# A change to a kernel

A Trainium2 kernel in Tile. Each change is traced through the code before it is run; then its result is given, and at the end why.

## The reference

~~~python
import numpy as np
def setup_inputs():
    m, k, n = 4096, 4096, 4096
    return {
        "a": np.random.randn(m, k).astype(np.float32),
        "b": np.random.randn(k, n).astype(np.float32),
        "alpha": np.float32(0.01),
    }
def reference(a: np.ndarray, b: np.ndarray, alpha: np.float32) -> np.ndarray:
    x = np.matmul(a, b)
    return np.where(x > 0, x, alpha * x)
import numpy as _np_drawn
_drawn = setup_inputs
def setup_inputs():
    _np_drawn.random.seed(242238721)
    return _drawn()
~~~

## The kernel

This version passes the check below.

~~~python
from contextlib import ExitStack
import concourse.bass as bass
import concourse.tile as tile
from concourse import mybir
from concourse._compat import with_exitstack
from concourse.masks import make_identity
P = 128
DT = mybir.dt.float16
BF16 = mybir.dt.bfloat16
FP32 = mybir.dt.float32
U32 = mybir.dt.uint32
SQUARE = mybir.ActivationFunctionType.Square
I32 = mybir.dt.int32
ADD = mybir.AluOpType.add
SUB = mybir.AluOpType.subtract
MULT = mybir.AluOpType.mult
MAX = mybir.AluOpType.max
MIN = mybir.AluOpType.min
LE = mybir.AluOpType.is_le
GE = mybir.AluOpType.is_ge
X = mybir.AxisListType.X
XY = mybir.AxisListType.XY
KC = 8
KW = KC * P
KU = 4
RUNS = [2, 1]
NT = 512
MT = 4
RM = MT * P
TURNS = [[0], [0, 1], [1, 2, 3], [2, 3]]
CACHED = 2
LAST = 1
EVEN = 4.0
GREATEST = 1e7
LEAST = 1.0
@with_exitstack
def kernel_body(
    ctx: ExitStack,
    tc: tile.TileContext,
    a: bass.AP,
    b: bass.AP,
    alpha,
    out: bass.AP,
):
    nc = tc.nc
    M, K = a.shape
    K2, N = b.shape
    assert K == K2 == KU * KW
    alpha = float(alpha)
    G = M // (2 * RM)
    J = N // (2 * NT)
    small_pool = ctx.enter_context(tc.tile_pool(name="small", bufs=1))
    a_pool = ctx.enter_context(tc.tile_pool(name="ablk", bufs=2))
    x_pool = ctx.enter_context(tc.tile_pool(name="x", bufs=3))
    b_pool = ctx.enter_context(tc.tile_pool(name="bblk", bufs=2))
    a16_pool = ctx.enter_context(tc.tile_pool(name="a16", bufs=3))
    c_pool = ctx.enter_context(tc.tile_pool(name="c", bufs=2))
    dram_pool = ctx.enter_context(tc.tile_pool(name="kept", bufs=1, space=bass.MemoryType.DRAM))
    psum_pool = ctx.enter_context(tc.tile_pool(name="psum", bufs=1, space=bass.MemoryType.PSUM))
    ident = small_pool.tile([P, P], DT, name="ident")
    make_identity(nc, ident)
    ctx.enter_context(tc.manual_schedule())
    w = small_pool.tile([P, NT], DT, name="w")
    nc.vector.memset(w, 0.0)
    x = small_pool.tile([P, 8], FP32, name="x")
    nc.vector.memset(x, 0.0)
    b_two = [x_pool.tile([P, KC // 2, 2 * NT], FP32, name="b_in", tag="x") for _ in range(2)]
    b_in = [b_two[c // 4][:, c % 4, :] for c in range(KC)]
    a_in = x_pool.tile([P, MT, KW], FP32, name="a_in", tag="x")
    per = KC // RUNS[0]
    src = b[:per * P, :2 * NT].rearrange("(p c) n -> p c n", p=P)
    half = per * P // 2
    nc.sync.dma_start(a_in[:, 0, :half], a[:P, :half])
    nc.scalar.dma_start(a_in[:, 0, half:2 * half], a[:P, half:2 * half])
    nc.scalar.dma_start(b_in[0][:, :NT], src[:, 0, :NT])
    nc.sync.dma_start(b_in[0][:, NT:], src[:, 0, NT:])
    nc.scalar.activation(x, x, SQUARE)
    wp = psum_pool.tile([P, NT], FP32, name="wp", tag="ps3")
    for _ in range(11):
        nc.tensor.matmul(wp, w[:, :P], w, start=True, stop=True)
    at = {}
    bt = {}
    def new_a(g, h, u):
        if (g, h, u) not in at:
            tag = f"a{h + 1}{u // 2 + 1}"
            at[g, h, u] = a_pool.tile([P, KC // 2, RM, 2], DT, name=tag, tag=tag)
        return at[g, h, u]
    def new_b(j, u, nt):
        if (j, u, nt) not in bt:
            tag = f"b{u // 2 + 1}{nt + 1}"
            bt[j, u, nt] = b_pool.tile([P, KC, NT], DT, name=tag, tag=tag)
        return bt[j, u, nt]
    def load_a(row, k0, kw, tiles, to, dt=DT):
        kc = kw // P
        held = []
        def fetch():
            a16 = a16_pool.tile([P, 4 * tiles, kw // 4], dt, name="a16")
            for q in range(4):
                src = a[row:row + tiles * P, k0 + q * kw // 4:k0 + (q + 1) * kw // 4]
                nc.gpsimd.dma_start(a16[32 * q:32 * q + 32], src.rearrange("(g i) w -> i g w", i=32))
            held.append(a16)
        def turn(t0=0, t1=tiles):
            parts = to(t0, t1)
            n = kc // 2 // len(parts)
            src = (held[0][:, 4 * t0:4 * t1, :].rearrange("p g w -> p (g w)").bitcast(U32)
                   .rearrange("p (g j c) -> p g c j", j=32, c=kc // 2))
            for i, part in enumerate(parts):
                nc.vector.transpose(
                    part.rearrange("p c m e -> p c (m e)").bitcast(U32)
                    .rearrange("p c (g i) -> p g c i", i=32),
                    src[:, :, i * n:(i + 1) * n, :],
                )
        turn.held = held
        return fetch, turn
    def pieces_a(g, h, u, urgent=False):
        if u >= 2 or g:
            return [whole_half(g, h, mt, u // 2) for mt in range(MT) if u % 2 == 0]
        tiles = 2 * RUNS[u]
        kw = KW // RUNS[u]
        def piece(mt, tiles, r):
            def to(t0, t1):
                rows = slice((mt + t0) * P, (mt + t1) * P)
                return [new_a(g, h, u)[:, r * kw // P // 2:(r + 1) * kw // P // 2, rows, :]]
            row = ((g * 2 + h) * MT + mt) * P
            return load_a(row, u * KW + r * kw, kw, tiles, to)
        pieces = [piece(mt, tiles, r) for mt in range(0, MT, tiles) for r in range(RUNS[u])]
        if urgent:
            pieces[:1] = [piece(mt, 2, 0) for mt in range(0, MT, 2)]
        return pieces
    def whole_half(g, h, mt, half):
        def to(t0, t1):
            rows = slice((mt + t0) * P, (mt + t1) * P)
            return [new_a(g, h, 2 * half + k)[:, :, rows, :] for k in range(2)]
        return load_a(((g * 2 + h) * MT + mt) * P, half * 2 * KW, 2 * KW, 1, to)
    def rows_of(mat, u, c, wide, whole):
        if u >= 2 or whole:
            per = 2 * KC
            k0 = u // 2 * 2 * KW
            c += u % 2 * KC
        else:
            per = KC // RUNS[u]
            k0 = u * KW + c // per * per * P
        return mat[k0:k0 + per * P, :].rearrange("(p c) n -> p c n", p=P)[:, c % per:c % per + wide, :]
    def b_rows(j, u, c, wide, nt=None, whole=False):
        n0 = j * 2 * NT + (nt or 0) * NT
        return rows_of(b[:, n0:n0 + (2 * NT if nt is None else NT)], u, c, wide, whole)
    def load_b(j, u, c, wide, nt):
        nc.gpsimd.dma_start(new_b(j, u, nt)[:, c:c + wide, :], b_rows(j, u, c, wide, nt))
    def place(g, h, mt, j, nt):
        row = ((g * 2 + h) * MT + mt) * P
        col = (j * 2 + nt) * NT
        return out[row:row + P, col:col + NT]
    def plain(t):
        return t.rearrange("p c m e -> p (c m e)").rearrange("p (c m) -> p c m", c=KC)
    def a_cols(t, c, mt, is_plain=False):
        rows = slice(mt * P, (mt + 1) * P)
        return plain(t)[:, c, rows] if is_plain else t[:, c // 2, rows, c % 2]
    def new_bank(i):
        return psum_pool.tile([P, NT], FP32, name="ps", tag=f"ps{i}")
    stats = small_pool.tile([P, 3, 2, 16], FP32, name="stats")
    nc.gpsimd.memset(stats[:, 0], 0.0)
    nc.gpsimd.memset(stats[:, 1], 3e38)
    nc.gpsimd.memset(stats[:, 2], 0.0)
    class Measure:
        def __init__(self, which, parts, pairs, room=None):
            self.which, self.parts, self.pairs, self.room = which, parts, pairs, room
            self.held = []
        def place(self, n):
            if self.room is not None:
                return self.room[:, n]
            return a16_pool.tile([P, 2048], BF16, name="sq", tag="a16")
        def square(self, n):
            to = self.place(n)
            nc.scalar.activation(to, self.parts[n], SQUARE)
            self.held.append(to)
        def begin(self):
            for n in range(3):
                self.square(n)
        def end(self):
            total, *more = self.held
            nc.vector.tensor_add(total, total, more[0])
            self.square(3)
            nc.vector.tensor_add(total, total, more[1])
            nc.vector.tensor_add(total, total, self.held[3])
            fold(self.which, total, self.place(2), self.pairs)
    def fold(which, total, turned, pairs, weight=1.0):
        n = 1024
        nc.vector.tensor_add(total[:, :n], total[:, :n], total[:, n:2 * n])
        if not pairs:
            n = 512
            nc.vector.tensor_add(total[:, :n], total[:, :n], total[:, n:2 * n])
        nc.vector.transpose(turned[:, :n].bitcast(U32), total[:, :n].bitcast(U32))
        r = small_pool.tile([P, 16], FP32, name="r")
        if pairs:
            nc.vector.tensor_reduce(r, turned[:, :n].rearrange("p (b k) -> p b k", k=64), axis=X, op=ADD)
        else:
            nc.vector.tensor_reduce(
                r.rearrange("p (b e) -> p b e", e=2),
                turned[:, :n].rearrange("p (b k e) -> p b e k", k=32, e=2), axis=X, op=ADD)
        if weight != 1.0:
            nc.vector.tensor_scalar(r, r, weight, None, op0=MULT)
        for n, op in enumerate((MAX, MIN, ADD)):
            nc.vector.tensor_tensor(stats[:, n, which], stats[:, n, which], r, op)
    class MeasureFirst(Measure):
        def end(self):
            for pairs, n in ((False, 0), (True, 2)):
                if n:
                    self.square(3)
                total = self.held[n]
                nc.vector.tensor_add(total, total, self.held[n + 1])
                fold(self.which, total, self.held[n + 1], pairs, 2.0)
    def halves(t):
        t = t.rearrange("p x y -> p (x y)") if len(t.shape) == 3 else t.rearrange("p c m e -> p (c m e)")
        return [t[:, :2048], t[:, 2048:]]
    def mm(ps, h, u, mt, nt, c, first, last):
        nc.tensor.matmul(
            ps, a_cols(at[0, h, u], c, mt, (h, u) == (0, 0)), bt[0, u, nt][:, c, :],
            start=first, stop=last,
        )
    steps = [
        (t // 2, t % 2, u, i == 0, i == len(turn) - 1)
        for t, turn in enumerate(TURNS)
        for i, u in enumerate(turn)
    ]
    fetches = []
    turns = []
    new = []
    seen = {0}
    for i, (_, h, u, _, _) in enumerate(steps):
        made = pieces_a(0, h, u, i == 1) if i else []
        more = []
        if u not in seen:
            more = [lambda u=u, c=c, nt=nt: load_b(0, u, c, 2, nt)
                    for c in range(0, KC, 2) for nt in range(2)]
        seen.add(u)
        new.append(bool(more))
        brought = [fetch for fetch, _ in made]
        ahead_of_a = 2 if i == 4 else 0
        fetches.append(brought[:3] + more[:ahead_of_a] + brought[3:] + more[ahead_of_a:])
        turns.append([turn for _, turn in made])
    part = {}
    stores = []
    def leaky(t):
        nc.vector.scalar_tensor_tensor(t, t, alpha, t, op0=MULT, op1=MAX if alpha <= 1 else MIN)
    def spill(t, h, mt, banks):
        for nt in range(2):
            kept = part[h][:, mt, nt * NT:(nt + 1) * NT]
            if t == 0:
                if nt:
                    nc.vector.tensor_copy(kept, banks[mt, nt])
                else:
                    nc.scalar.copy(kept, banks[mt, nt])
            else:
                nc.vector.tensor_add(kept, banks[mt, nt], kept)
    def leave_first(h, mt):
        kept = part[h][:, mt, :]
        leaky(kept)
        row = (h * MT + mt) * P
        if h == 0:
            nc.sync.dma_start(out[row:row + P, :2 * NT], kept)
        else:
            stores.append((out[row:row + P, :2 * NT], kept))
    runs = RUNS[0]
    rw = per * P
    a_rounded = a_pool.tile([P, MT, KW], DT, name="a_rounded", tag="a22")
    order = [("b", 0), ("a", 0, 0, 1), ("a", 1, 0, 1), ("a", 2, 0, 1), ("a", 3, 0, 1)]
    order += [("b", 1), ("b", 2), ("a", 0, 1, 2), ("b", 3), ("a", 2, 1, 1), ("a", 3, 1, 1)]
    order += [("b", c) for c in range(4, KC)]
    for what, i, *more in order:
        if what == "a":
            r, tiles = more
            k = slice(r * rw, (r + 1) * rw)
            src = a[i * P:(i + tiles) * P, k].rearrange("(t p) k -> p t k", p=P)
            if (i, r) != (0, 0):
                nc.sync.dma_start(a_in[:, i:i + tiles, k], src)
        elif i:
            nc.sync.dma_start(b_in[i], b_rows(0, 0, i, 1)[:, 0, :])
    a0 = new_a(0, 0, 0)
    both = []
    def round_a(i, r, tiles):
        k = slice(r * rw, (r + 1) * rw)
        nc.vector.tensor_copy(a_rounded[:, i:i + tiles, k], a_in[:, i:i + tiles, k])
    def turn_a(i, r, tiles):
        k = slice(r * rw, (r + 1) * rw)
        shared = r and tiles == 1
        if shared and i == MT - 1:
            turned = both.pop()
        else:
            tag = "ps7" if r else f"ps{4 + i}"
            turned = psum_pool.tile([P, per, 2 if r else 1, P], DT, name="turned", tag=tag)
        if shared and i < MT - 1:
            both.append(turned)
        cols = a_rounded[:, :, k].rearrange("m t (p c) -> m t c p", c=per)
        for t in range(tiles):
            slot = i - (MT - 2) if shared else t
            for c in range(per):
                nc.tensor.transpose(turned[:, c, slot, :], cols[:, i + t, c, :], ident)
        if both:
            return
        first = MT - 2 if shared else i
        to = plain(a0)[:, r * per:(r + 1) * per, first * P:(i + tiles) * P]
        turned = turned.rearrange("p c t m -> p c (t m)")
        copy = nc.vector.tensor_copy if r else nc.scalar.copy
        copy(to, turned)
    def round_b(i):
        for nt, copy in ((0, nc.scalar.copy), (1, nc.vector.tensor_copy)):
            copy(new_b(0, 0, nt)[:, i, :], b_in[i][:, nt * NT:(nt + 1) * NT])
    there = {"a": [], "b": []}
    waiting = []
    late = []
    banks = {}
    open_bank = {"late": False}
    def mm0(mt, c, nt, stop=False):
        if (mt, nt) == (MT - 1, 1) and not open_bank["late"]:
            late.append(c)
            return
        started = (mt, nt) in banks
        if not started:
            banks[mt, nt] = new_bank(2 * mt + nt)
        mm(banks[mt, nt], 0, 0, mt, nt, c, not started, stop)
    def work(keep=0):
        now = waiting[:len(waiting) - keep]
        del waiting[:len(now)]
        for nt in range(2):
            for mt, c in now:
                mm0(mt, c, nt)
    def ahead(n):
        return next(m for m in range(len(order) - n) if order[n + 1 + m][0] == "b")
    round_a(*order[1][1:])
    for n, (what, i, *more) in enumerate(order):
        if what == "a":
            r, tiles = more
            if n > 1:
                round_a(i, r, tiles)
            turn_a(i, r, tiles)
            work(2 if r and ahead(n) else 0)
            there["a"] += [(i + t, r) for t in range(tiles)]
            waiting += [(i + t, c) for t in range(tiles) for c in there["b"] if c // per == r]
        else:
            round_b(i)
            work()
            there["b"].append(i)
            waiting += [(mt, i) for mt, r in there["a"] if i // per == r]
            if n < len(order) - 1:
                work(2 if ahead(n) else 1)
        if (what, i) == ("b", 3):
            nc.gpsimd.tensor_copy(x[:, :1], new_b(0, 0, 0)[:, 3, :1])
        if (what, i) == ("a", MT - 1) and more[0]:
            open_bank["late"] = True
            for c in late:
                mm0(MT - 1, c, 1)
    room = x_pool.tile([P, 4, KC // 2 * RM], BF16, name="room", tag="x")
    part[0] = x_pool.tile([P, MT, 2 * NT], FP32, name="part", tag="x")
    for fetch in fetches[1]:
        fetch()
    for nt in range(2):
        for mt, c in waiting:
            mm0(mt, c, nt, stop=c == KC - 1)
    turns[1][0](0, 1)
    for mt in range(MT):
        spill(0, 0, mt, banks)
        if mt == 0:
            turns[1][0](1, 2)
    turns[1][1]()
    turns[1][2]()
    for fetch in fetches[2]:
        fetch()
    for i in range(1, len(steps)):
        t, h, u, first, last = steps[i]
        head = 0 if not new[i] else KC // 2 if last else KC
        groups = [([(mt, c) for c in range(head) for mt in range(MT)], None)]
        if i == 4:
            groups[0][0].sort(key=lambda x: (x[1] // 2, x[0] == MT - 1))
        if i == 1:
            head = KC // RUNS[u]
            groups = [([(mt, c) for mt in range(MT) for c in range(head)], None)]
        groups += [([(mt, c) for c in range(head, KC)], mt if last else None) for mt in range(MT)]
        following = turns[i + 1] if i + 1 < len(steps) else []
        where = [0, 3] if len(following) < 4 else range(4)
        if i > 1 and i + 1 < len(steps):
            for fetch in fetches[i + 1]:
                fetch()
        if i == 5:
            for u, nt in ((u, nt) for u in range(2) for nt in range(2)):
                for c in range(0, KC, 4):
                    load_b(1, u, c, 4, nt)
        t, h, u, first, last = steps[i]
        if first:
            banks = {(mt, nt): new_bank(2 * mt + nt) for mt in range(MT) for nt in range(2)}
            if h not in part:
                part[h] = x_pool.tile([P, MT, 2 * NT], FP32, name="part", tag="x")
        for g, (todo, leaves) in enumerate(groups):
            for mt, c in todo:
                for nt in range(2):
                    mm(banks[mt, nt], h, u, mt, nt, c, first and c == 0, last and c == KC - 1)
            if i == 5 and g > 1:
                spill(t, h, leaves, banks)
            for piece, turn in enumerate(following):
                if where[piece] == g:
                    turn()
            if leaves is not None and (i != 5 or g == 1):
                spill(t, h, leaves, banks)
            if leaves is not None and t and i != 5:
                leave_first(h, leaves)
        if i == 5:
            for mt in range(MT):
                leave_first(h, mt)
        if i == 5:
            first_measure = Measure(0, halves(at[0, 1, 0]) + halves(at[0, 1, 1]), True, room)
            first_measure.begin()
        if i == 6:
            first_measure.end()
    kept = dram_pool.tile([2, KU * KW, NT], DT, name="kept")
    kept_t = {name: dram_pool.tile([2, P, KC * NT], DT, name=f"kept_{name}") for name in ("t3", "t2")}
    kept_last = dram_pool.tile([2, 2, P, KC * NT], DT, name="kept_last")
    regions = [(0, j) for j in range(1, J)]
    regions += [(g, j) for g in range(1, G) for j in ([2, 0, 3, 1] if g < G - 1 else [2, 0, 1, 3])]
    def fetch_b(i, quads, ks):
        if i >= len(regions):
            return
        for half, nt in quads:
            for k in ks:
                fetch_unit(i, 2 * half + k, nt)
    def move_t(name, t, k, out, queue=nc.sync):
        ends = kept_t[name][k], t.rearrange("p c n -> p (c n)")
        queue.dma_start(*(ends if out else ends[::-1]))
    def fetch_unit(i, u, nt):
        g, j = regions[i]
        half = u // 2
        t = b_pool.tile([P, KC, NT], DT, name="b", tag=f"b{half + 1}{nt + 1}")
        have_b[i, u, nt] = t
        if g > 1 and j == CACHED and (half, nt) == (0, 1):
            move_t("t3", t, u, False)
        elif g and j == CACHED:
            nc.sync.dma_start(t, rows_of(kept[nt], u, 0, KC, True))
        elif g and j == LAST and half:
            nc.sync.dma_start(t.rearrange("p c n -> p (c n)"), kept_last[u - 2, nt])
        else:
            for c in range(0, KC, 4):
                nc.gpsimd.dma_start(t[:, c:c + 4, :], b_rows(j, u, c, 4, nt, g > 0))
            if j == CACHED:
                wide = KC // (RUNS + [1, 1])[u]
                for c in range(0, KC, wide):
                    nc.sync.dma_start(rows_of(kept[nt], u, c, wide, False), t[:, c:c + wide, :])
    have_b = {(0, u, nt): bt[1, u, nt] for u in range(2) for nt in range(2)}
    s = {}
    whole_s = {}
    first_a = at[0, 0, 0]
    def flat(t):
        if t is first_a:
            return plain(t).rearrange("p (c e) m -> p c m e", e=2)
        return t.rearrange("p c m e -> p (c m e)")
    def like(t, other):
        return t if other is first_a else t.rearrange("p c m e -> p (c m e)")
    def a_sum(to, x0, x1, op):
        if x0 is first_a or x1 is first_a:
            f = lambda t: flat(t) if t is first_a else t
        else:
            f = flat
        nc.vector.tensor_tensor(f(to), f(x0), f(x1), op)
    def new_s(g, name):
        t = whole_s[g, name] = x_pool.tile([P, 2, KC // 2, RM, 2], DT, name=name, tag="x")
        for k in range(2):
            s[g, name, k] = t[:, k]
        return t
    def sum_a(g, name):
        blk = lambda h, half, k: at[g, h, 2 * half + k]
        if name != "s3" and (g, name, 0) not in s:
            new_s(g, name)
        for k in range(2):
            if name == "s1":
                a_sum(s[g, "s1", k], blk(1, 0, k), blk(1, 1, k), ADD)
            elif name == "s2":
                a_sum(s[g, "s2", k], s[g, "s1", k], blk(0, 0, k), SUB)
            elif name == "s3":
                s[g, "s3", k] = blk(1, 0, k)
                a_sum(s[g, "s3", k], blk(0, 0, k), blk(1, 0, k), SUB)
            else:
                a_sum(s[g, "s4", k], blk(0, 1, k), s[g, "s2", k], SUB)
    def operand(g, name, k):
        if name[0] == "s":
            return s[g, name, k]
        return at[g, int(name[1]) - 1, 2 * (int(name[2]) - 1) + k]
    def b_sum(to, x0, x1, op):
        f = lambda t: t.rearrange("p c n -> p (c n)")
        nc.vector.tensor_tensor(f(to), f(x0), f(x1), op)
    def measure(i, which, x, y):
        if which:
            tiles = [have_b[i, 2 * x + k, y] for k in ((1, 0) if regions[i][0] else (0, 1))]
        else:
            tiles = [at[regions[i][0], x, 2 * y + k] for k in range(2)]
        parts = halves(tiles[0]) + halves(tiles[1])
        if tiles[0] is first_a:
            return MeasureFirst(which, parts, None)
        return Measure(which, parts, not which)
    junk = small_pool.tile([P, NT], BF16, name="junk")
    rows_made = []
    def square_rows(piece, n, to):
        for q in range(4):
            nc.scalar.activation(junk, piece[:, q, :], SQUARE, accum_out=to[:, 4 * n + q:4 * n + q + 1])
    def note_rows(but=0):
        while len(rows_made) > but:
            r = rows_made.pop(0)
            for n, op in enumerate((MAX, MIN, ADD)):
                nc.vector.tensor_tensor(stats[:, n, 0], stats[:, n, 0], r, op)
    def judge(line):
        ends = small_pool.tile([P, 3, 2], FP32, name="ends")
        for n, op in enumerate((MAX, MIN, ADD)):
            nc.vector.tensor_reduce(ends[:, n], stats[:, n], axis=X, op=op)
        lines = dram_pool.tile([P, 6], FP32, name="lines")
        nc.sync.dma_start(lines, ends.rearrange("p n w -> p (n w)"))
        nc.sync.dma_start(line, lines.rearrange("p k -> (p k)").rearrange("(o k) -> o k", o=1))
        yield
        by = line.rearrange("o (p n w) -> o n w p", n=3, w=2)
        most, least, total, ok, more = (
            small_pool.tile([1, 2], FP32, name=name) for name in ("most", "least", "total", "ok", "more"))
        for t, n, op in ((most, 0, MAX), (least, 1, MIN), (total, 2, ADD)):
            nc.vector.tensor_reduce(t, by[:, n], axis=X, op=op)
        nc.vector.tensor_scalar(more, least, EVEN, None, op0=MULT)
        nc.vector.tensor_tensor(ok, most, more, LE)
        for t, limit, op in ((most, GREATEST, LE), (least, LEAST, GE), (total, 1e30, LE)):
            nc.vector.tensor_scalar(more, t, limit, None, op0=op)
            nc.vector.tensor_tensor(ok, ok, more, MULT)
        good = small_pool.tile([1, 1], I32, name="good")
        nc.vector.tensor_tensor(good, ok[:, :1], ok[:, 1:], MULT)
        yield good
    A11, A12, A22 = (0, 0, 0), (0, 0, 1), (0, 1, 1)
    B11, B12, B21, B22 = ((1, half, nt) for half in range(2) for nt in range(2))
    EARLY = {
        (1, 0): [B11], (1, 3): [B11], (2, 0): [B12, B21], (2, 3): [B21], (2, 1): [B12], (3, 1): [B11, B21],
    }
    MEASURED = {
        (0, 1): (None, [A11, B22], B12, B11), (0, 2): (B21, [B22, A22], B12, A12),
        (3, 0): (B22, [], None, None), (3, 3): (B22, [], None, None),
    }
    PRODUCTS = [("a11", 0, 0), ("a12", 1, 0), ("s2", 0, 0), ("s3", 0, 1), ("s1", 0, 0), ("a22", 1, 0), ("s4", 1, 1)]
    HALF = NT // 2
    QUARTER = KC * HALF
    kept_s2 = dram_pool.tile([2, P, KC * RM], DT, name="kept_s2")
    kept_q = {name: dram_pool.tile([4, P, QUARTER], DT, name=f"kept_q{name}") for name in ("a22", "s4")}
    kept_s3 = dram_pool.tile([P, QUARTER], DT, name="kept_s3")
    kept_x21 = {name: dram_pool.tile([P, QUARTER], DT, name=f"kept_x{name}") for name in ("a22", "s4")}
    side = 0
    def a_quarter(t):
        return t.rearrange("p (c m e) -> p c m e", m=HALF, e=2)
    def b_quarter(t):
        return t.rearrange("p (c n) -> p c n", n=HALF)
    def quarters_of_b(i, half, nt):
        return {(k, n): have_b[i, 2 * half + k, nt][:, :, n * HALF:(n + 1) * HALF]
                for k in range(2) for n in range(2)}
    def quarters_of_a(g, name):
        return {(h, k): operand(g, name, k)[:, :, h * HALF:(h + 1) * HALF, :] for h in range(2) for k in range(2)}
    def t3_of_b(y):
        nc.vector.tensor_tensor(y[0, 1], y[1, 1], y[0, 1], SUB)
    def sums_of_b(y, to, some=(2, 4, 1)):
        tt = nc.vector.tensor_tensor
        f = lambda n: b_quarter(to[n])
        if 2 in some:
            tt(f(2), y[0, 1], y[0, 0], ADD)
        if 4 in some:
            tt(f(4), y[1, 0], f(2), SUB)
        if 1 in some:
            tt(f(1), y[1, 1], f(2), SUB)
    def sums_of_a(g, name, room):
        x = {key: q.rearrange("p c m e -> p c (m e)") for key, q in quarters_of_a(g, name).items()}
        made = {}
        def make(n, x0, x1, op):
            made[n] = room(n)
            f = lambda t: made[t].rearrange("p (c m) -> p c m", m=2 * HALF) if isinstance(t, int) else x[t]
            nc.vector.tensor_tensor(f(n), f(x0), f(x1), op)
            nc.sync.dma_start(kept_q[name][n - 1], made[n])
        make(1, (1, 0), (1, 1), ADD)
        make(2, 1, (0, 0), SUB)
        make(3, (0, 0), (1, 0), SUB)
        make(4, (0, 1), 2, SUB)
    def x21(g, name):
        return operand(g, name, 0)[:, :, HALF:, :]
    def by_chunk(t):
        return t.rearrange("p c m e -> p c (m e)") if len(t.shape) == 4 else t.rearrange("p (c m) -> p c m", m=2 * HALF)
    def keep_x21(g, name):
        if g < G - 1:
            nc.sync.dma_start(by_chunk(kept_x21[name]), by_chunk(x21(g, name)))
    def load_x21(g, name):
        if g:
            for c in range(KC // 2):
                nc.sync.dma_start(by_chunk(x21(g, name))[:, c], by_chunk(kept_x21[name])[:, c])
    def sums_of_s3(g, some, room=None):
        x = {key: by_chunk(q) for key, q in quarters_of_a(g, "s3").items()}
        rooms = s3_rooms(g)
        sx = {n: by_chunk(room) for n, room in rooms.items()}
        for n in some:
            if n == 4:
                sx[4] = by_chunk(room)
            x0, x1, op = {1: (x[1, 0], x[1, 1], ADD), 2: (sx[1], x[0, 0], SUB),
                          3: (x[0, 0], x[1, 0], SUB), 4: (x[0, 1], sx[2], SUB)}[n]
            nc.vector.tensor_tensor(sx[n], x0, x1, op)
            if n == 4:
                nc.sync.dma_start(kept_s3, room)
    def s3_rooms(g):
        return {1: x21(g, "a22"), 2: x21(g, "s4"), 3: x21(g, "s3")}
    def load_sums(name, to, which, queue=nc.sync):
        for n in which:
            queue.dma_start(to[n], kept_q[name][n - 1])
    def quarter_product(xq, yq, to, first=False, by_row=False, banks=1):
        order = [(c, m) for c in range(KC) for m in range(2)]
        if by_row:
            order = [(c, m) for m in range(2) for c in range(KC)]
        for c, m in order:
            rows = slice(m * P, (m + 1) * P)
            nc.tensor.matmul(
                to[m], xq[:, c // 2, rows, c % 2], yq[:, c, :],
                start=first and c == 0 and m < banks, stop=c == KC - 1, skip_group_check=True,
            )
    def into(bank):
        return [bank[:, m * HALF:(m + 1) * HALF] for m in range(2)]
    def pair(bank):
        return bank.rearrange("p (m n) -> p m n", m=2)
    def new_a16(_=None):
        return a16_pool.tile([P, QUARTER], DT, name="q16", tag="a16")
    def load_s2(g, k, later=False):
        t = s[g, "s2", k]
        if later:
            nc.vector.memset(t[:, 0, :1, :1], 0.0)
        nc.sync.dma_start(t.rearrange("p c m e -> p (c m e)"), kept_s2[k])
    def keep_s2(g):
        for k in range(2):
            nc.sync.dma_start(kept_s2[k], s[g, "s2", k].rearrange("p c m e -> p (c m e)"))
    def next_a(g, h, half):
        made = [p for k in range(2) for p in pieces_a(g, h, 2 * half + k)]
        return made
    in_quarters = False
    for i, (g, j) in enumerate(regions):
        ks = (1, 0) if in_quarters else (0, 1)
        late_s2 = in_quarters
        final = i == len(regions) - 1
        turning = i + 1 < len(regions) and regions[i + 1][0] != g
        B = lambda half, nt, k: have_b[i, 2 * half + k, nt]
        ybank = 0 if i % 2 == 0 else 4
        zbank = 4 - ybank
        def product(n, banks, first):
            name, half, nt = PRODUCTS[n]
            todo = [(k, c) for k in ks for c in range(KC)]
            order = [(mt, k, c) for k, c in todo for mt in range(MT)]
            if n == 0 and late_s2:
                order = [(mt, k, c) for k in ks for mts in ((0, 1), (2, 3)) for c in range(KC) for mt in mts]
            for mt, k, c in order:
                t = operand(g, name, k)
                nc.tensor.matmul(
                    banks[mt], a_cols(t, c, mt, t is first_a), B(half, nt, k)[:, c, :],
                    start=first and (k, c) == todo[0], stop=(k, c) == todo[-1], skip_group_check=not first,
                )
        def new_c(side):
            pairs = [c_pool.tile([P, 2, NT], FP32, name="c", tag=f"c{side}") for _ in range(2)]
            return pairs, [pairs[mt // 2][:, mt % 2, :] for mt in range(MT)]
        def keep(banks, side):
            pairs, kept = new_c(side)
            for mt in range(MT):
                nc.scalar.copy(kept[mt], banks[mt])
            return pairs, kept
        def fourth_in_quarters(banks, tq, sx):
            pairs, kept = new_c(side)
            b = quarters_of_b(i, 0, 1)
            x = quarters_of_a(g, "s3")
            one, other, third, fourth = banks
            t = lambda n: b_quarter(tq[n])
            block = lambda r, n: pairs[r][:, :, n * HALF:(n + 1) * HALF]
            quarter_product(x[0, 1], b[1, 0], into(fourth), True)
            quarter_product(x[0, 0], b[0, 0], into(one), True)
            nc.scalar.copy(block(0, 0), pair(one))
            if not turning:
                quarter_product(sx[4], b[1, 1], into(other), True)
            quarter_product(x[1, 1], t(4), into(third), True)
            nc.scalar.copy(block(1, 0), pair(third))
            quarter_product(sx[2], t(2), into(one))
            nc.scalar.copy(block(0, 1), pair(one))
            quarter_product(sx[1], t(1), into(third), True)
            nc.scalar.copy(block(1, 1), pair(third))
            quarter_product(sx[3], b[0, 1], into(one))
            if turning:
                quarter_product(sx[4], b[1, 1], into(other), True)
            return pairs, kept, [(block(r, n), pair(bank)) for r, n, bank in (
                (0, 0, fourth), (0, 1, other), (0, 1, third), (1, 0, one), (1, 1, one))]
        def sixth_in_quarters(pairs, banks, v_pairs, v, y, tq, sq):
            b = quarters_of_b(i, 1, 0)
            x = quarters_of_a(g, "a22")
            one, other, third, fourth = banks
            t = lambda n: b_quarter(tq[n])
            sx = lambda n: a_quarter(sq[n])
            next_t, next_s = {}, {}
            y7 = quarters_of_b(i, 1, 1)
            def more(r, n, t):
                block = pairs[r][:, :, n * HALF:(n + 1) * HALF]
                nc.vector.tensor_add(block, pair(t), block)
            def following(n, room=None):
                next_s[n] = new_a16() if room is None else room
                load_sums("s4", next_s, (n,), nc.scalar)
            quarter_product(x[0, 0], b[0, 0], into(one), True)
            add(v[:2], y[:2])
            more(0, 0, one)
            add(v[2:], y[2:])
            quarter_product(sx(1), t(1), into(other), True)
            more(1, 1, other)
            following(4)
            next_t[2] = tq[1]
            quarter_product(x[0, 1], b[1, 0], into(fourth), True)
            leave(v_pairs, 1, 1)
            quarter_product(sx(2), t(2), into(one))
            following(2)
            more(0, 1, one)
            sums_of_b(y7, next_t, (2,))
            more(0, 0, fourth)
            quarter_product(sx(4), b[1, 1], into(other))
            following(1, sq[4])
            next_t[4] = tq[2]
            sums_of_b(y7, next_t, (4,))
            more(0, 1, other)
            quarter_product(sx(3), b[0, 1], into(one))
            following(3)
            more(1, 0, one)
            more(1, 1, one)
            quarter_product(x[1, 1], t(4), into(third), True)
            more(1, 0, third)
            next_t[1] = tq[4]
            sums_of_b(y7, next_t, (1,))
            return next_t, next_s
        def seventh_in_quarters(y, one, other, tq, sq):
            pairs, kept = new_c(side)
            b = quarters_of_b(i, 1, 1)
            x = quarters_of_a(g, "s4")
            t = lambda n: b_quarter(tq[n])
            sx = lambda n: a_quarter(sq[n])
            block = lambda r, n: pairs[r][:, :, n * HALF:(n + 1) * HALF]
            onto = lambda r, n: [y[2 * r + m][:, n * HALF:(n + 1) * HALF] for m in range(2)]
            quarter_product(x[0, 1], b[1, 0], onto(0, 0))
            quarter_product(x[0, 0], b[0, 0], into(one), True)
            nc.scalar.copy(block(0, 0), pair(one))
            quarter_product(sx(4), b[1, 1], onto(0, 1))
            quarter_product(x[1, 1], t(4), onto(1, 0))
            quarter_product(sx(2), t(2), into(one))
            nc.scalar.copy(block(0, 1), pair(one))
            quarter_product(sx(1), t(1), into(other), True)
            nc.vector.tensor_add(block(0, 1), pair(other), block(0, 1))
            quarter_product(sx(3), b[0, 1], into(one))
            for n in (1, 0):
                nc.scalar.copy(block(1, n), pair(one))
            nc.vector.tensor_add(block(1, 1), pair(other), block(1, 1))
            for mt in range(MT):
                nc.vector.tensor_add(kept[mt], y[mt], kept[mt])
            return pairs
        def seventh_at_the_end(y, one, other, tq, sq, one_more):
            pairs, kept = new_c(side)
            b = quarters_of_b(i, 1, 1)
            x = quarters_of_a(g, "s4")
            t = lambda n: b_quarter(tq[n])
            sx = lambda n: a_quarter(sq[n])
            block = lambda r, n: pairs[r][:, :, n * HALF:(n + 1) * HALF]
            part = lambda t, n: t[:, n * HALF:(n + 1) * HALF]
            onto = lambda r, n: [part(y[2 * r + m], n) for m in range(2)]
            ones = [part(bank, 0) for bank in (one, one_more)]
            def more(mt, n, bank):
                nc.vector.tensor_add(part(kept[mt], n), bank, part(kept[mt], n))
            quarter_product(x[0, 0], b[0, 0], ones, True, banks=2)
            for m in range(2):
                nc.scalar.copy(part(kept[m], 0), ones[m])
            for mt in (2, 3):
                nc.scalar.copy(part(kept[mt], 1), part(y[mt], 1))
            quarter_product(x[0, 1], b[1, 0], onto(0, 0))
            for mt in range(2):
                more(mt, 0, part(y[mt], 0))
            leaky(block(0, 0))
            even = nc.values_load(good[0:1, 0:1], min_val=0, max_val=1)
            quarter_product(sx(2), t(2), ones)
            for m in range(2):
                nc.scalar.copy(part(kept[m], 1), ones[m])
            quarter_product(sx(1), t(1), into(other), True)
            for r in (1, 0):
                nc.vector.tensor_add(block(r, 1), pair(other), block(r, 1))
            quarter_product(sx(4), b[1, 1], onto(0, 1))
            for mt in range(2):
                more(mt, 1, part(y[mt], 1))
            leaky(block(0, 1))
            quarter_product(sx(3), b[0, 1], ones, by_row=True)
            for m in range(2):
                more(2 + m, 1, ones[m])
                nc.scalar.copy(part(kept[2 + m], 0), ones[m])
            leaky(block(1, 1))
            quarter_product(x[1, 1], t(4), onto(1, 0), by_row=True)
            for mt in (2, 3):
                more(mt, 0, part(y[mt], 0))
                leaky(part(kept[mt], 0))
            return even, [(place(g, 0, mt, j, 1), kept[mt]) for mt in range(MT)]
        def add(acc, banks):
            for to, bank in zip(acc, banks):
                nc.vector.tensor_add(to, bank, to)
        def add_v():
            for to, more in zip(u2_pairs, v_pairs):
                f = lambda t: t.rearrange("p m n -> p (m n)")
                nc.vector.tensor_add(f(to), f(to), f(more))
        def leave(pairs, h, nt):
            for r, t in enumerate(pairs):
                leaky(t.rearrange("p m n -> p (m n)"))
                for m in range(2):
                    nc.sync.dma_start(place(g, h, 2 * r + m, j, nt), t[:, m, :])
        if i == 0:
            for u, nt in ((2, 0), (2, 1), (3, 0), (3, 1)):
                fetch_unit(0, u, nt)
            for to, kept_part in stores:
                nc.gpsimd.dma_start(to, kept_part)
            sum_a(g, "s1")
            sum_a(g, "s2")
        coming = {}
        if turning:
            for h in range(2):
                for half in range(2):
                    coming[h, half] = next_a(g + 1, h, half)
        def fetch_a(h, half, n):
            if n == 0:
                coming["rows", h, half] = small_pool.tile([P, 16], FP32, name="rows", tag=f"rows{half}")
            coming[h, half][n][0]()
        def square_a(h, half, n):
            square_rows(coming[h, half][n][1].held[0], n, coming["rows", h, half])
            if n == MT - 1:
                rows_made.append(coming["rows", h, half])
        def turn_a_in(h, half, n):
            coming[h, half][n][1]()
            square_a(h, half, n)
        def bring_a(h, half, some=range(MT)):
            if turning:
                for n in some:
                    fetch_a(h, half, n)
                    turn_a_in(h, half, n)
        y = [new_bank(ybank + mt) for mt in range(MT)]
        z = [new_bank(zbank + mt) for mt in range(MT)]
        middle, late_ones, fifth, sixth = MEASURED.get((g, j), (None, [], None, None))
        middle = middle and measure(i, *middle)
        late_ones = [measure(i, *x) for x in late_ones]
        first_of_group = i == 0 or regions[i - 1][0] != g
        in_quarters = g > 0 and not turning
        in_fourth = in_quarters and not first_of_group
        second_of_group = in_fourth and regions[i - 2][0] != g
        early = [measure(i, *block) for block in EARLY.get((g, j), [])]
        for m in early[:1]:
            m.begin()
        if first_of_group and g:
            keep_s2(g)
        product(0, y, True)
        if second_of_group:
            sums_of_s3(g, (2,))
        for n, m in enumerate(early):
            if n:
                m.begin()
            m.end()
        have_t2 = g > 1 and j == CACHED
        if have_t2:
            for k in ks:
                t = have_b[i, k, 0] = b_pool.tile([P, KC, NT], DT, name="b", tag="b11")
                move_t("t2", t, k, False, nc.scalar)
        u1_pairs, u1 = keep(y, side)
        if middle:
            middle.begin()
        for k in ks:
            if have_t2:
                break
            b_sum(B(0, 1, k), B(1, 1, k), B(0, 1, k), SUB)
            if late_s2 and k == ks[0]:
                load_s2(g, ks[1], True)
            b_sum(B(0, 0, k), B(0, 1, k), B(0, 0, k), ADD)
            if g == 1 and j == CACHED:
                move_t("t3", B(0, 1, k), k, True)
                move_t("t2", B(0, 0, k), k, True)
        if middle:
            middle.end()
        note_rows()
        if first_of_group:
            sum_a(g, "s3")
            if g:
                sum_a(g, "s4")
        bring_a(0, 0, range(3 if g else 4))
        product(1, z, True)
        add(u1, z)
        leave(u1_pairs, 0, 0)
        if g:
            bring_a(0, 0, [3])
        if in_fourth:
            tq = {n: new_a16() for n in (2, 4)}
            sx4 = new_a16()
            if not second_of_group:
                nc.sync.dma_start(sx4, kept_s3)
            t3_of_b(quarters_of_b(i, 0, 1))
            sums_of_b(quarters_of_b(i, 0, 1), tq, (2,))
            if second_of_group:
                sums_of_s3(g, (4,), sx4)
            sums_of_b(quarters_of_b(i, 0, 1), tq, (4,))
        if (g, j) == (0, LAST):
            for nt in range(2):
                for k in ks:
                    nc.sync.dma_start(kept_last[k, nt], B(1, nt, k).rearrange("p c n -> p (c n)"))
        if i == 0:
            sum_a(g, "s4")
        for k in ks[:1] if in_fourth else ks:
            b_sum(B(1, 0, k), B(1, 0, k), B(0, 0, k), SUB)
        if turning and g:
            t3_of_b(quarters_of_b(i, 0, 1))
            for n in range(3):
                fetch_a(0, 1, n)
        if not g:
            bring_a(0, 1)
        product(2, y, False)
        if late_ones:
            late_ones[0].begin()
        u2_pairs, u2 = keep(y, 1 - side)
        if g:
            t = x_pool.tile([P, 4, QUARTER], DT, name="q", tag="x")
        if in_fourth:
            tq[1] = t[:, 3]
            sums_of_b(quarters_of_b(i, 0, 1), tq, (1,))
            b_sum(B(1, 0, ks[1]), B(1, 0, ks[1]), B(0, 0, ks[1]), SUB)
        elif turning and g:
            tq, sx4 = {2: t[:, 0], 4: t[:, 1], 1: t[:, 2]}, t[:, 3]
            sums_of_b(quarters_of_b(i, 0, 1), tq, (2, 4, 1))
            nc.sync.dma_start(sx4, kept_s3)
        for k in ks:
            b_sum(B(0, 0, k), B(1, 1, k), B(0, 0, k), SUB)
        if late_ones:
            late_ones[0].end()
        if in_quarters and first_of_group:
            keep_x21(g, "s4")
            sums_of_a(g, "s4", lambda n: t[:, {1: 3, 2: 0, 3: 2, 4: 1}[n]])
            sq = {4: t[:, 3]}
            sums_of_a(g, "a22", lambda n: sq.setdefault(n, sq[4] if n == 4 else new_a16()))
            keep_x21(g, "a22")
        z = [new_bank(zbank + mt) for mt in range(MT)]
        if in_fourth or turning and g:
            v_pairs, v, parts = fourth_in_quarters(z, tq, {**s3_rooms(g), 4: a_quarter(sx4)})
            if turning:
                for n in range(3):
                    turn_a_in(0, 1, n)
            for to, bank in parts:
                nc.vector.tensor_add(to, bank, to)
            if turning:
                add_v()
        else:
            product(3, z, True)
            v_pairs, v = keep(z, side)
        if in_fourth:
            sq = {n: t[:, 3] if n == 4 else new_a16() for n in (1, 2, 3, 4)}
            load_sums("a22", sq, (1, 2, 3, 4))
        if in_quarters:
            tq = {2: t[:, 0], 1: t[:, 1], 4: t[:, 2]}
        fetch_b(i + 1, [(0, 1)], (1, 0) if in_fourth else (0, 1) if turning and g else ks)
        if turning:
            new_s(g + 1, "s2")
            if g:
                bring_a(0, 1, [3])
            note_rows(1)
            for n in range(3):
                fetch_a(1, 0, n)
            turn_a_in(1, 0, 0)
            fetch_a(1, 0, 3)
            load_x21(g, "a22")
            load_x21(g, "s4")
        for m in late_ones[1:]:
            m.begin()
            m.end()
        if final:
            judged = judge(b_pool.tile([1, P * 6], FP32, name="line", tag="b12"))
            next(judged)
        if in_quarters:
            t3_of_b(quarters_of_b(i, 1, 0))
            sums_of_b(quarters_of_b(i, 1, 0), tq)
            t3_of_b(quarters_of_b(i, 1, 1))
            add_v()
            if final:
                good = next(judged)
        product(4, y, False)
        if turning:
            new_s(g + 1, "s1")
        if in_quarters:
            tq, sq = sixth_in_quarters(u2_pairs, [new_bank(zbank + mt) for mt in range(MT)], v_pairs, v, y, tq, sq)
        else:
            add(v, y)
            leave(v_pairs, 1, 1)
        if turning:
            for n in range(1, MT):
                turn_a_in(1, 0, n)
            note_rows(1)
        if fifth:
            fifth = measure(i + 1, *fifth)
            fifth.begin()
            fifth.end()
        fetch_b(i + 1, [(0, 0)], ks)
        if not in_quarters:
            product(5, z, g > 0)
            add(u2[::-1], z[::-1])
        fetch_b(i + 1, [(1, 0)], (1, 0) if in_quarters else ks)
        bring_a(1, 1, range(3))
        leave(u2_pairs, 1, 0)
        if sixth:
            sixth = measure(i + sixth[0], *sixth)
            sixth.begin()
            sixth.end()
        if turning:
            note_rows()
            fetch_a(1, 1, 3)
            coming[1, 1][3][1]()
            for name in ("s1", "s2"):
                sum_a(g + 1, name)
        if in_quarters:
            if first_of_group:
                sums_of_s3(g, (1, 3))
            rest = y, new_bank(zbank + 3), new_bank(zbank + 2), tq, sq
            if final:
                even, last = seventh_at_the_end(*rest, new_bank(zbank + 1))
            else:
                kept_c = seventh_in_quarters(*rest)
                fetch_b(i + 1, [(1, 1)], (1, 0))
                new_s(g, "s2")
                load_s2(g, 1)
                leave(kept_c, 0, 1)
        else:
            product(6, y, False)
            fetch_b(i + 1, [(1, 1)], ks)
            kept_c, _ = keep(y, side)
            if turning:
                square_a(1, 1, 3)
            leave(kept_c, 0, 1)
        side = 1 - side
    back = dram_pool.tile([MT, P, NT], FP32, name="back")
    about_to_leave = 2 * regions[-1][0], 2 * regions[-1][1] + 1
    with tc.If(even == 0):
        for m in range(M // RM):
            a_blocks = []
            for u in range(KU):
                t = a_pool.tile([P, KC // 2, RM, 2], BF16, name="a", tag=f"a{u // 2 + 1}{m % 2 + 1}")
                for mt in range(0, MT, 2):
                    to = lambda t0, t1: [t[:, :, (mt + t0) * P:(mt + t1) * P, :]]
                    fetch, turn = load_a((m * MT + mt) * P, u * KW, KW, 2, to, BF16)
                    fetch()
                    turn()
                a_blocks.append(t)
            for n in range(N // NT):
                banks = [new_bank(n % 2 * 4 + mt) for mt in range(MT)]
                cols = slice(n * NT, (n + 1) * NT)
                for u in range(KU):
                    t = b_pool.tile([P, KC, NT], BF16, name="b", tag=f"b{u // 2 + 1}{n % 2 + 1}")
                    src = b[u * KW:(u + 1) * KW, cols].rearrange("(p c) n -> p c n", p=P)
                    nc.gpsimd.dma_start(t, src)
                    for c in range(KC):
                        for mt in range(MT):
                            nc.tensor.matmul(
                                banks[mt], a_cols(a_blocks[u], c, mt), t[:, c, :],
                                start=(u, c) == (0, 0), stop=(u, c) == (KU - 1, KC - 1),
                            )
                for mt in range(MT):
                    t = c_pool.tile([P, 2, NT], FP32, name="c", tag=f"c{side}")[:, 0]
                    nc.scalar.copy(t, banks[mt])
                    leaky(t)
                    if (m, n) == about_to_leave:
                        nc.sync.dma_start(back[mt], t)
                        nc.gpsimd.dma_start(last[mt][1], back[mt])
                    else:
                        nc.sync.dma_start(out[(m * MT + mt) * P:(m * MT + mt + 1) * P, cols], t)
    for to, t in last:
        nc.sync.dma_start(to, t)
_INS = ['a', 'b', 'alpha']
_OUTS = [((4096, 4096), 'float32')]
_NUMBERS = {'alpha': 0.009999999776482582}
def kernel(**inputs):
    import numpy as _np
    import concourse.bacc as _bacc
    import concourse.tile as _tile
    from concourse import mybir as _mybir
    from concourse.bass_utils import run_bass_kernel_spmd as _run
    nc = _bacc.Bacc("TRN2", target_bir_lowering=False, num_devices=1)
    arrays, args = {}, []
    for name in _INS:
        if name in _NUMBERS:
            args.append(_NUMBERS[name])
            continue
        a = _np.ascontiguousarray(inputs[name])
        if a.dtype.kind in "iu":
            a = a.astype(_np.int64)
        arrays[f"in_{name}_dram"] = a
        args.append(nc.dram_tensor(f"in_{name}_dram", a.shape, _mybir.dt.from_np(a.dtype), kind="ExternalInput").ap())
    for i, (shape, dtype) in enumerate(_OUTS):
        dt = _mybir.dt.from_np(_np.dtype(dtype))
        args.append(nc.dram_tensor(f"out_{i}_dram", shape, dt, kind="ExternalOutput").ap())
    with _tile.TileContext(nc) as tc:
        kernel_body(tc, *args)
    r = _run(nc, [arrays], core_ids=[0])
    got = tuple(r.results[0][f"out_{i}_dram"] for i in range(len(_OUTS)))
    return got[0]
~~~

## The check

Each version is built for the chip and then run in the instruction-level simulator with its race detector on. The run must end, and the outputs must be finite and agree with the reference within bounds. A version can fail by a data race, a semaphore race, a deadlock, NaN or inf, wrong values, a read of memory that it has not written, or a refusal by the build. The simulator fills memory that was never written with NaN and refuses most reads of bytes that still belong to an earlier tile. Tile gives a tile its slot at its first write; tiles of one tag take their slots in the order in which the code first writes them, while other ready work may be reordered; a deadlock over slots is found when the kernel is built.

## Change 1, to the kernel above

~~~diff
--- before.py
+++ after.py
@@ -845,7 +845,7 @@
             keep_s2(g)
         product(0, y, True)
         if second_of_group:
-            sums_of_s3(g, (2,))
+            sums_of_s3(g, (2, 4), new_a16())
         for n, m in enumerate(early):
             if n:
                 m.begin()
@@ -884,13 +884,9 @@
         if in_fourth:
             tq = {n: new_a16() for n in (2, 4)}
             sx4 = new_a16()
-            if not second_of_group:
-                nc.sync.dma_start(sx4, kept_s3)
+            nc.sync.dma_start(sx4, kept_s3)
             t3_of_b(quarters_of_b(i, 0, 1))
-            sums_of_b(quarters_of_b(i, 0, 1), tq, (2,))
-            if second_of_group:
-                sums_of_s3(g, (4,), sx4)
-            sums_of_b(quarters_of_b(i, 0, 1), tq, (4,))
+            sums_of_b(quarters_of_b(i, 0, 1), tq, (2, 4))
         if (g, j) == (0, LAST):
             for nt in range(2):
                 for k in ks:
~~~

### Trace

1. The diff, hunk by hunk.
- Hunk 1: after `product(0, y, True)` in the second region of a group, `sums_of_s3(g, (2,))` becomes `sums_of_s3(g, (2, 4), new_a16())`. A new [P, 2048] fp16 tile of tag `a16` (pool `bufs=3`) is first written there, and the store to `kept_s3` moves with it.
- Hunk 2a: `sx4` is always loaded by `nc.sync.dma_start(sx4, kept_s3)`, no longer computed in place for the second region.
- Hunk 2b: the sums 2 and 4 of B merge into one call; the writes to `tq[2]` and `tq[4]` keep their order.

2. Which regions change? G = 4096/1024 = 4 and J = 4. `regions` is (0,1), (0,2), (0,3), then (1,2), (1,0), (1,3), (1,1), then the same for g=2, then (3,2), (3,0), (3,1), (3,3). `second_of_group` needs `in_fourth` and `regions[i - 2][0] != g`, so i = 4, 8, 12: (1,0), (2,0), (3,0).

3. Are the values of sum 4 the same? n=2 writes `sx[2]` (x21 of s4) from `sx[1]` (x21 of a22, made at the end of the previous region by `sums_of_s3(g, (1, 3))`) and x[0,0]. n=4 then reads x[0,1] of s3 and `sx[2]`. `by_chunk` reshapes the new room to [P, 4, 512], matching the other operands. All are fp16 in SBUF on VectorE. Nothing rewrites s3's x[0,1] between the old place and the new one. The values agree.

4. Does the load of `sx4` see the stored bytes? The store in `sums_of_s3`, `nc.sync.dma_start(kept_s3, room)`, comes earlier in the code than the load. The Trainium skill (DMA: Bandwidth & Descriptors) says one queue does not order dependent DMAs, so a completion wait is needed. `kept_s3` is a pool tile, whose write and read Tile tracks and joins with a semaphore. This closes.

5. Slots of `a16` in hunk 2: `sx4`, `tq[2]`, `tq[4]` are first written in that order, three tiles for three slots, once earlier ones are released. `sx4` is last read in `fourth_in_quarters`, as before. No cycle arises at this place.

6. Slots of `a16` in hunk 1: what holds them at that point? At i=4, `EARLY[(1, 0)]` is `[B11]`, so `early` has one `Measure` with `room=None`. Before `product(0, ...)` the code runs `for m in early[:1]: m.begin()`. `begin` calls `square(0)`, `square(1)`, `square(2)`; each takes `a16_pool.tile([P, 2048], BF16, name="sq", tag="a16")`. That is 3 tiles in 3 slots, kept in `self.held`.

7. When do those three release? All are read again in `end()`: `nc.vector.tensor_add(total, total, more[0])` is the last use of the second, `nc.vector.tensor_add(total, total, more[1])` of the third, and `fold` the last use of the first. `m.end()` stands after the changed call, in `for n, m in enumerate(early)`.

8. So the room is the fourth `a16` tile while three are live. Its first write is `nc.vector.tensor_tensor(sx[4], ...)` on VectorE and needs a slot. The first release comes from a VectorE `tensor_add` that the code places after it. Could another engine free a slot? The squares on ScalarE are the only other accessors, and `end()` still reads each tile. No.

9. Could VectorE take the later `tensor_add` first? The body enters `tc.manual_schedule()`, whose body is not printed; its name indicates that each engine keeps the written order. The passing code is arranged for that: `end()` puts the add of `more[0]` before `square(3)`, freeing a slot before the fourth tile. Where it fetches four pieces ahead, the blocked write is a GpSimd DMA and the freeing turn is on VectorE, so in-order engines still progress. Here writer and freer share VectorE. If ready work could pass on that engine, the add would free a slot and the cycle would vanish; that is the remaining doubt.

10. i=8 repeats it: `EARLY[(2, 0)]` is `[B12, B21]`, and the first of these has begun before the room. At i=12, (3, 0) is absent from `EARLY`, and its `middle` begins after the room's store, so that region is free of it.

11. Weighing: values, operands and DRAM order hold. At region (1, 0) the write of the new tile waits for a slot that only a later VectorE instruction can release, a circular wait over slots that the build would find. The forecast is deadlock, with a small chance that reordering on VectorE dissolves it.

Verdict before the run: it deadlocks (chance of passing: 12 in 100).

### Result

The version deadlocked.

~~~text
DeadlockException: Deadlock detected!
Tile b_4159 (needed by I-4160, InstDMACopy from kernel.py::440) is waiting for a slot of tag 'b12' of pool 'bblk' (bufs=2); all of that tag's slots are held by b_3379, b_3382.
Tile q16_3838 (needed by I-3840, InstTensorTensor from kernel.py::596) is waiting for a slot of tag 'a16' of pool 'a16' (bufs=3); all of that tag's slots are held by sq_3768, sq_3770, sq_3772.
If the tiles on a line above must be live at the same time, raise bufs= for their tag or give some of them another tag.
  line 1084, in kernel: with _tile.TileContext(nc) as tc:
~~~

## Trying a fix

Step 8 found this fault: `q16_3838` is the room, needed by I-3840 in `sums_of_s3`, and `sq_3768`, `sq_3770`, `sq_3772` fill the three `a16` slots until the later `m.end()`. The `b12` wait of `b_4159` is likely its consequence. The call must follow the `early` loop.

~~~diff
--- before.py
+++ after.py
@@ -845,10 +845,10 @@
             keep_s2(g)
         product(0, y, True)
-        if second_of_group:
-            sums_of_s3(g, (2, 4), new_a16())
         for n, m in enumerate(early):
             if n:
                 m.begin()
             m.end()
+        if second_of_group:
+            sums_of_s3(g, (2, 4), new_a16())
         have_t2 = g > 1 and j == CACHED
         if have_t2:
~~~

After the loop, every square tile has had its last use earlier on VectorE, so the room gets a slot. Its own slot is freed by the store, which the sync queue holds before the load of `sx4`. The sums read the same unchanged quarters, and no tile is added. What remains is a hidden second slot cycle, for instance over `b12`, which looks unlikely. Chance of passing: 90 in 100.

The patched version passed the check.

The pass confirms that the move behind the `early` loop cures the fault, and the `b12` wait is gone with it; the patched version was not run on a chip. Sum 4 still goes out early through `kept_s3`. Given up is sum 2's place ahead of `m.end()`: it now stands after the measures in regions (1, 0) and (2, 0).

## Why change 1 failed

The rule is that a tile cannot take a slot whose only release comes later in the order of the engine that does its first write. The message shows `bufs=3` and the three `sq` tiles that hold the slots; that VectorE keeps the written order is inferred from the deadlock, since the body of `manual_schedule()` is not printed. Before the change, `sx4` was first written in place after `m.end()`, and the early call wrote only sum 2, into `x21(g, "s4")`, which needs no `a16` slot.

On a chip. The build stops while the instructions are being ordered, so no program exists and nothing reaches a chip.

The trace in hindsight. The forecast was right. Steps 6 to 8 decided it.

Step 9 rested on the unprinted body of `manual_schedule()` and left open whether the add could pass the blocked write; the result settles that it did not. Step 10's repeat at (2, 0) was not run separately, since the build stopped; in the patched version the call follows both `early` measures there, and the whole passes. The trace did not foresee the `b12` line, which is likely a consequence: it disappeared with the same move.

To carry over. When a change moves a tile's first write earlier within a shared tag, count the tiles of that tag live at the new place, and, if they exceed `bufs`, check that under a manual schedule some instruction can free a slot without coming later on the engine of the write, or waiting, on any engine, for one that does.
